# A change to a kernel

A Trainium2 kernel in raw Bass. Each change is traced through the code before it is run; then its result is given, and at the end why.

## The inputs

From the reference program:

~~~python
D_MODEL = 1024
BATCH = 1
SEQ = 256
DEPTH = 1
GLA_HEADS = 4
GLA_DK = D_MODEL // 8
GLA_DV = D_MODEL // 4
GLA_LOWRANK = 16
GLA_GATE_NORM = 16.0
GLA_CHUNK = 64
MOBA_HEADS = 8
MOBA_HD = D_MODEL // 8
MOBA_BLOCK = 256
MOBA_TOPK = 3
MOBA_Q_CHUNK = 16
ROPE_THETA = 500000.0
ROPE_DIM = MOBA_HD // 4
PEER_HEADS = 8
PEER_NKEYS = 128
PEER_N_EXPERTS = PEER_NKEYS * PEER_NKEYS
PEER_DKEY = 256
PEER_TOPK = 16
PEER_TOKEN_CHUNK = 128
DEEPNORM_ALPHA = (2.0 * DEPTH) ** 0.25
DEEPNORM_BETA = (8.0 * DEPTH) ** -0.25
LN_EPS = 1e-5
RMS_EPS = 1e-6
NEG_INF = -1e30
GLA_QK_W = GLA_HEADS * GLA_DK
GLA_V_W = GLA_HEADS * GLA_DV
MOBA_W = MOBA_HEADS * MOBA_HD
IN_SPLITS = (GLA_QK_W, GLA_QK_W, GLA_V_W, GLA_V_W, GLA_LOWRANK, MOBA_W, MOBA_W, MOBA_W, D_MODEL, D_MODEL)
IN_IS_VALUE = (False, False, True, False, False, False, False, True, False, False)
IN_WIDTH = sum(IN_SPLITS)
IN_SPLIT_POINTS = tuple(int(v) for v in np.cumsum(IN_SPLITS)[:-1])
def setup_inputs(seed: int = 0) -> dict:
    key = jax.random.key(seed)
    ks = jax.random.split(key, 16)
    f32 = jnp.float32
    def nrm(k, shape, s):
        return jax.random.normal(k, shape, f32) * s
    col_scale = jnp.concatenate([jnp.full((w,), DEEPNORM_BETA if is_v else 1.0, f32)
                                 for w, is_v in zip(IN_SPLITS, IN_IS_VALUE)])
    return {
        "x": nrm(ks[0], (BATCH, SEQ, D_MODEL), 1.0),
        "w_in": nrm(ks[1], (DEPTH, D_MODEL, IN_WIDTH), D_MODEL ** -0.5) * col_scale,
        "gla_w_decay": nrm(ks[2], (DEPTH, GLA_LOWRANK, GLA_QK_W), GLA_LOWRANK ** -0.5),
        "gla_b_decay": nrm(ks[3], (DEPTH, GLA_QK_W), 0.1),
        "gla_norm_g": 1.0 + nrm(ks[4], (DEPTH, GLA_DV), 0.02),
        "w_out": nrm(ks[5], (DEPTH, D_MODEL, D_MODEL), D_MODEL ** -0.5 * DEEPNORM_BETA),
        "ln1_g": 1.0 + nrm(ks[6], (DEPTH, D_MODEL), 0.02),
        "ln1_b": nrm(ks[7], (DEPTH, D_MODEL), 0.02),
        "peer_w_q": nrm(ks[8], (DEPTH, D_MODEL, PEER_HEADS * PEER_DKEY), D_MODEL ** -0.5),
        "peer_sub_keys": nrm(ks[9], (DEPTH, 2, PEER_NKEYS, PEER_DKEY // 2), (PEER_DKEY // 2) ** -0.5),
        "peer_u": nrm(ks[10], (DEPTH, PEER_N_EXPERTS, D_MODEL), D_MODEL ** -0.5),
        "peer_v": nrm(ks[11], (DEPTH, PEER_N_EXPERTS, D_MODEL), DEEPNORM_BETA),
        "ln2_g": 1.0 + nrm(ks[12], (DEPTH, D_MODEL), 0.02),
        "ln2_b": nrm(ks[13], (DEPTH, D_MODEL), 0.02),
    }
def setup_inputs(seed=0):
    import zlib
    import numpy as np
    out = dict(_drawn_inputs(seed))
    spreads = {}
    factors = {'gla_norm_g': 3.701, 'ln2_g': 2.89, 'ln2_b': 2.747}
    for name, (base, spread) in spreads.items():
        noise = np.random.default_rng([zlib.crc32(name.encode()), seed]).standard_normal(out[name].shape)
        drawn = base * np.exp(spread * noise) if base else spread * noise
        out[name] = __import__('jax').numpy.asarray(drawn.astype(out[name].dtype))
    for name, factor in factors.items():
        out[name] = (out[name] * factor).astype(out[name].dtype)
    return out
~~~

## The kernel

This version passes the check below. Parts that the changes do not touch are left out, as marked.

~~~python
import numpy as np
import concourse.bass as bass
from concourse import mybir
from concourse.alu_op_type import AluOpType as ALU
F32 = mybir.dt.float32
F32R = mybir.dt.float32r
BF16 = mybir.dt.bfloat16
U32 = mybir.dt.uint32
ACT = mybir.ActivationFunctionType
AX = mybir.AxisListType
P = 128
SEQ, D = 256, 1024
NT = SEQ // P
KC = D // P
W = 1024
NS = 4
AHEAD = NS - 1
GH, GDK, GDV, GLR, GC = 4, D // 8, D // 4, 16, 64
NCH = SEQ // GC
GATE_NORM = 16.0
MH, HD = 8, D // 8
# ... lines 22 to 27 left out
CW = 512
ORDER = (("q_b", 1024), ("k_b", 1024), ("v_b", 1024), ("q_a", 512), ("k_a", 512),
         ("v_a", 1024), ("r_a", 1024), ("gate_b", 1024), ("gate_a", 1024))
WIDTH_IN = (("q_a", 512), ("k_a", 512), ("v_a", 1024), ("r_a", 1024), ("lr", 16), ("q_b", 1024),
            ("k_b", 1024), ("v_b", 1024), ("gate_a", 1024), ("gate_b", 1024))
AT = {}
_o = 0
for _n, _w in ORDER:
    AT[_n] = _o
    _o += _w
PW = _o
NCHUNK = PW // CW
TILES_IN = NCHUNK * 4
TILES_OUT = D // P
# ... lines 42 to 44 left out
T_OUT = TILES_IN
T_Q = T_OUT + TILES_OUT
T_U = T_Q + TILES_Q
T_V = T_U + TILES_U
T_END = T_V + TILES_V
DVE_COLS = 3 * W // 4
LOOPED = 6
HEADS = 4 * LOOPED
HEAD_STEPS = dict(transposes=0, qk_copy=1, scores=2, maxima=3, exp=4, probs=5, probs_copy=6,
                  output=7, normalize=8)
GLA_TP, GLA_QK, GLA_WITHIN, GLA_COPIES = 47, (48, 49), 51, 52
# ... lines 56 to 67 stand in the diff
        self.first, self.i, self.per = first, i, per
        self.slot = first % NS
    def plus(self, n):
        return Tile(self.first + n, self.i, self.per)
    def number(self, add=0):
        return self.first + add if self.i is None else self.i * self.per + (self.first + add)
    def round(self, times=1, add=0):
        r = self.first // NS * times + add
        return r if self.i is None else self.i * (self.per // NS * times) + r
class Chain:
# ... lines 78 to 94 left out
    def do(self, ins):
        self.step(ins)
        self.wait()
# ... lines 98 to 100 left out
def hold(eng, sem, value, spare):
    eng.wait_ge(sem, value)
    eng.sem_inc(spare, 1)
def layer(nc, x, xT, w_lr, w_tiles_in, w_tiles_out, w_tiles_q, w_tiles_u, w_tiles_v, w_decay,
# ... lines 105 to 107 left out
    def place(name, shape, dt=F32, alias=None):
        size = int(np.prod(shape[1:])) * (2 if dt is BF16 else 4)
        offset = at[0] if alias is None else alias
        t = nc.alloc_sbuf_tensor_at(name, shape, dt, offset=offset)
        if alias is None:
            at[0] += (size + 31) // 32 * 32
        return t
    ring_at = at[0]
    raw = place("raw", [P, NS, W])
    wlo = place("wlo", [P, NS, W], F32R, alias=ring_at)
    whi = place("whi", [P, NS, W], F32R)
    act_at = at[0]
    ahi = place("ahi", [P, KC, SEQ], F32R)
    alo = place("alo", [P, KC, SEQ], F32R)
    hot_size = BLK * P * 4
    hot_i = [place(f"hot_i{b}", [P, BLK, P], alias=act_at + b * hot_size) for b in range(2)]
    hot_j = [place(f"hot_j{b}", [P, BLK, P], alias=act_at + (2 + b) * hot_size) for b in range(2)]
    xt = place("xt", [P, NT, D])
    ident = place("ident", [P, P])
    keys = place("keys", [P, 2, NK])
    iota = place("iota", [P, P])
# ... lines 129 to 134 stand in the diff
    xraw_at = at[0]
    xraw = place("xraw", [P, KC, SEQ])
    rope_t = place("rope_t", [P, 4, 2 * MH, HALF])
    state = place("state", [P, NCH - 1, GH, GDV], alias=xraw_at)
    g1b = place("g1b", [P, D])
    b1b = place("b1b", [P, D])
# ... lines 141 to 149 left out
    scan_mask = place("scan_mask", [P, SEQ])
# ... lines 151 to 153 left out
    wlr = place("wlr", [P, KC, GLR])
    lrT = place("lrT", [GLR, SEQ])
    wdec = place("wdec", [GLR, GH * GDK])
# ... lines 157 to 195 left out
    hhi = place("hhi", [P, NS, SEQ], F32R)
    hlo = place("hlo", [P, NS, SEQ], F32R)
    g2b = place("g2b", [P, D])
    b2b = place("b2b", [P, D])
    assert at[0] <= nc.sbuf_usable_end, at[0]
    ps = nc.alloc_psum_tensor("ps", [P, 8, CW], F32)
    HID = (2, 3, 4, 5)
    Y_BANKS = (4, 5, 2, 3)
    DS_BANKS = ((4, 5), (6, 7), (4, 5))
    OUTB = (6, 7, 0, 1)
    names = ("raw_full0 raw_full1 raw_full2 raw_full3 in_xT0 in_xT1 in_xT2 in_xT3 in_lr in_x in_small in_ln1 in_ln2 hi_ready "
# ... lines 207 to 214 stand in the diff
    class s:
        pass
    raw_full = [S[f"raw_full{n}"] for n in range(NS)]
    in_xT = [S[f"in_xT{n}"] for n in range(NS)]
    block = nc.Block()
    block.__enter__()
# ... lines 221 to 223 left out
    def _(sp):
        def load(tile, src, wait=True):
            if wait:
                sp.wait_ge(S["tiles_used"], tile.number(1 - NS))
            sp.dma_start(raw[:, tile.slot, :], src).then_inc(raw_full[tile.slot], 16)
        for k in range(NS):
            sp.dma_start(xraw[:, 2 * k:2 * k + 2, :], xT[:, 2 * k:2 * k + 2, :]).then_inc(in_xT[k], 16)
            load(Tile(k), w_tiles_in[k, :, :], wait=False)
        sp.dma_start(wlr[:, :, :], w_lr).then_inc(S["in_lr"], 16)
        for dst, src in ((wdec[:, :], w_decay), (bdec[:, :], b_decay), (rope_c[:, :, :], cos),
                         (rope_s[:, :, :], sin), (keys[:, :, :], keysT),
                         (gnorm[:, :], norm_g.to_broadcast([P, GDV]))):
            sp.dma_start(dst, src).then_inc(S["in_small"], 16)
        for first, n, src, skip in ((0, TILES_IN, w_tiles_in, 1), (T_OUT, TILES_OUT, w_tiles_out, 0),
                                    (T_Q, TILES_Q, w_tiles_q, 0), (T_U, TILES_U, w_tiles_u, 0),
                                    (T_V, TILES_V, w_tiles_v, 0)):
# ... lines 240 to 249 stand in the diff
    def _(pool):
        own = Chain(pool, S["pool_own"], S["spare"])
        def split_lo(tile):
            pool.wait_ge(S["hi_ready"], tile.number(1))
            pool.tensor_tensor(wlo[:, tile.slot, DVE_COLS:], raw[:, tile.slot, DVE_COLS:],
                               whi[:, tile.slot, DVE_COLS:].bitcast(F32), ALU.subtract)\
                .then_inc(S["lo_ready_pool"], 1)
        for m in range(AHEAD):
# ... lines 258 to 263 left out
        own.do(pool.iota(iota[:, :], [[1, P]], base=0, channel_multiplier=0,
                         allow_small_or_imprecise_dtypes=True))
        own.step(pool.memset(scan_mask[:, :].rearrange("p (c t) -> p c t", t=GC)[:, :, 0:1], 0.0))
        own.step(pool.affine_select(out=ident[:, :], in_=ident[:, :], compare_op=ALU.not_equal, fill=1.0,
                                    base=0, pattern=[[-1, P]], channel_multiplier=1))
# ... lines 269 to 272 left out
        own.do(pool.affine_select(out=chunk_mask[:, :], in_=chunk_mask[:, :], compare_op=ALU.is_ge,
                                  fill=0.0, base=0, pattern=[[1, P]], channel_multiplier=-1))
        own.do(pool.memset(chunk_mask[0:GC, GC:P], 0.0))
        pool.sem_inc(S["consts"], 1)
        for m in range(4):
            split_lo(Tile(m + AHEAD))
        pool.dma_start(xt[:, :, :], x.rearrange("(t p) d -> p t d", p=P)).then_inc(S["in_x"], 16)
        pool.dma_start(g1b[:, :], ln1_g.to_broadcast([P, D])).then_inc(S["in_ln1"], 16)
        pool.dma_start(b1b[:, :], ln1_b.to_broadcast([P, D])).then_inc(S["in_ln1"], 16)
        with pool.Fori(1, LOOPED - 2) as i:
            for k in range(4):
                split_lo(Tile(k, i, 4).plus(AHEAD))
        def rope():
            pool.wait_ge(S["in_small"], 96)
            for t in range(NT):
                pool.wait_ge(S[("evac_act", "evac_dve")[t]], 4)
                heads = proj[:, t, 0:2 * D].rearrange("p (h d) -> p h d", d=HD)
# ... lines 290 to 292 left out
                for n, (a, b) in enumerate(((x1, c), (x2, sn), (x1, sn), (x2, c))):
                    own.step(pool.tensor_tensor(rope_t[:, n, :, :], a, b, ALU.mult))
                    if n % 2:
                        yield
                own.wait()
                own.step(pool.tensor_tensor(x1, rope_t[:, 0, :, :], rope_t[:, 1, :, :], ALU.subtract))
                own.do(pool.tensor_tensor(x2, rope_t[:, 2, :, :], rope_t[:, 3, :, :], ALU.add))
                yield
        stretches = rope()
        for m in range(4 * (LOOPED - 2), 4 * LOOPED):
# ... lines 303 to 309 stand in the diff
                    pool.wait_ge(S["gates_f"], 1)
                    r = proj[:, t, AT["r_a"]:AT["r_a"] + D].rearrange("p (h v) -> p h v", v=GDV)
                    pool.tensor_tensor(r, r, gnorm[:, None, :].to_broadcast([P, GH, GDV]), ALU.mult)\
                        .then_inc(S["gates_p"], 1)
                if m == TIMES_GATE_B[t]:
                    pool.wait_ge(S["gates_f"], 2)
                    pool.wait_ge(S["mo_out"], MH)
# ... lines 317 to 325 stand in the diff
                split_lo(Tile(T_Q + k, i, NS).plus(AHEAD))
        def scale_j(n, b, i=None):
            if i is None:
                pool.wait_ge(S["hot_ready"], n + 1)
                if n >= HOTS:
                    pool.wait_ge(S["g_done"], n + 1 - HOTS)
# ... lines 332 to 336 left out
            pool.tensor_tensor(hot_j[b % HOTS][:, 0:POOL_TOKS, :],
                               raw_j[b % HOTS][:, :, 0:POOL_TOKS].rearrange("p j n -> p n j"),
                               g[:, :, None].to_broadcast([P, POOL_TOKS, P]), ALU.mult)\
                .then_inc(S["j_scaled"], 1)
        pool.wait_ge(S["selT_done"], 1)
        pool.wait_ge(S["tiles_used"], T_V)
        for n in range(GB):
            scale_j(n, n)
        with pool.Fori(1, SEQ // BLK // GB) as i:
            for b in range(GB):
                scale_j(None, b, i)
        pool.wait_ge(S["g_used"], SEQ // 8)
        pool.dma_start(g2b[:, :], ln2_g.to_broadcast([P, D])).then_inc(S["in_ln2"], 16)
        pool.dma_start(b2b[:, :], ln2_b.to_broadcast([P, D])).then_inc(S["in_ln2"], 16)
        with pool.Fori(0, TILES_V // NS - 1) as i:
# ... lines 352 to 357 stand in the diff
        def split_hi(tile):
            act.wait_ge(raw_full[tile.slot], tile.round(16, 16))
            act.activation(whi[:, tile.slot, :], raw[:, tile.slot, :], ACT.Copy)\
                .then_inc(S["hi_ready"], 1)
        def evac(c, bank, dst, reg):
            if reg:
                spare_hold(act, S["tiles_used"], c)
            else:
                act.wait_ge(S["tiles_used"], c)
            act.activation(dst, ps[:, bank, :], ACT.Copy).then_inc(S["evac_act"], 1)
        for k in range(NS):
            act.wait_ge(in_xT[k], 16)
            act.activation(ahi[:, 2 * k:2 * k + 2, :], xraw[:, 2 * k:2 * k + 2, :], ACT.Copy)\
                .then_inc(S["act_split_hi"], 1)
            if k < AHEAD:
                split_hi(Tile(k))
        for k in range(8):
# ... lines 375 to 382 stand in the diff
                split_hi(tile.plus(AHEAD))
                if k % 4 == 3:
                    evac(tile.number(1), 2 * (k // 4), proj[:, 0, bass.ds((i * 2 + k // 4) * CW, CW)], True)
        act.wait_ge(S["z_read"], 1)
        z, l = gla[0][:, :, :, :], gla[1][:, :, :, :]
        own.do(act.activation(l, z, ACT.Abs))
        own.do(act.activation(l, l, ACT.Exp, scale=-1.0))
        act.activation(l, l, ACT.Ln, bias=1.0).then_inc(S["gl_l"], 1)
# ... lines 391 to 396 stand in the diff
            if h is not None:
                act.wait_ge(S["mo_max"], h + 1)
                for t, (a, b) in enumerate(((0, P), (P, 3 * P))):
                    act.activation(probs[:, h % 2, a:b], masked[:, h % 2, a:b], ACT.Exp,
                                   bias=nmax[:, h % 2, t:t + 1], scale=scale,
                                   accum_out=rowsum[:, h % 4, t:t + 1]).then_inc(S["mo_exp"], 1)
            h = head_at("qk_copy", m)
            if h is not None:
                act.wait_ge(S["mo_tp"], h + 1)
                act.activation(qk[:, h % 2, :], ps[:, 4, :], ACT.Copy).then_inc(S["mo_qk"], 1)
            if m == SILU:
                act.wait_ge(S["evac_dve"], 12)
                act.wait_ge(S["evac_act"], 12)
                v = proj[:, :, AT["r_a"]:AT["r_a"] + D]
                own.do(act.activation(v, v, ACT.Silu))
                act.sem_inc(S["gates_f"], 1)
            if m == GLA_COPIES:
                act.wait_ge(S["gl_mm"], 1)
                for t in range(NT):
                    act.activation(ksT[:, t, :, :].rearrange("p h d -> p (h d)"), ps[:, 4 + t, :], ACT.Copy)\
                        .then_inc(S["gl_ks"], 1)
            if m == GATE_B:
                act.wait_ge(S["evac_dve"], 14)
                act.wait_ge(S["evac_act"], 14)
                v = proj[:, :, AT["gate_b"]:AT["gate_b"] + D]
                own.do(act.activation(v, v, ACT.Sigmoid))
                act.sem_inc(S["gates_f"], 1)
            for t in range(NT):
                if m == GLA_SSQ[t]:
                    act.wait_ge(S["gl_o"], t + 1)
                    for h in range(GH):
                        own.do(act.activation(square[:, :], gla_banks(t, h), ACT.Square,
                                              accum_out=ssq[:, t * GH + h:t * GH + h + 1]))
                    act.sem_inc(S["gl_ssq"], 1)
                if m == GLA_SQRT[t]:
                    act.wait_ge(S["gl_var"], t + 1)
                    act.activation(rrms[:, t * GH:(t + 1) * GH], ssq[:, t * GH:(t + 1) * GH], ACT.Sqrt)\
                        .then_inc(S["gl_sqrt"], 1)
            if m == GATE_A:
# ... lines 436 to 441 stand in the diff
            if q == 3 and c == LOOPED + 1:
                act.wait_ge(S["gl_sum"], 1)
                own.do(act.activation(gla[1][:, :, :, :], gla[0][:, :, :, :], ACT.Exp,
                                      scale=-1.0 / GATE_NORM))
                own.step(act.activation(gla[0][:, :, :, :], gla[0][:, :, :, :], ACT.Exp,
                                        scale=1.0 / GATE_NORM))
            if q == 3 and c == LOOPED + 2:
                act.activation(gla[3][:, :, :, :], gla[2][:, :, :, :], ACT.Exp, scale=1.0 / GATE_NORM)
# ... lines 450 to 472 stand in the diff
                act.activation(ahi[:, 4 * j:4 * j + 4, t * P:(t + 1) * P],
                               ps[:, 2 + 2 * t + j, :].rearrange("p (k n) -> p k n", n=P), ACT.Copy)\
                    .then_inc(S["act_split_hi"], 1)
        with act.Fori(0, TILES_Q // 4) as i:
            for k in range(4):
                tile = Tile(T_Q + k, i, 4)
                split_hi(tile.plus(AHEAD))
                act.wait_ge(S["tiles_used"], tile.number(1))
                act.activation(qs[:, k % 2, :], ps[:, HID[k], 0:SEQ], ACT.Copy).then_inc(S["q_copied"], 1)
        with act.Fori(0, NT * PH - 1) as i:
            for k in range(8):
                tile = Tile(T_U + k, i, 8)
                if k > 0:
                    split_hi(tile.plus(AHEAD))
                spare_hold(act, S["tiles_used"], tile.number(1))
                act.activation(H[:, bass.ds(i * 8 + k, 1), :].rearrange("p a n -> p (a n)"),
                               ps[:, HID[k % 4], 0:SEQ], ACT.Gelu).then_inc(S["hid_used"], 1)
                if k == 0:
                    split_hi(tile.plus(AHEAD))
        for m in range(T_V - 8, T_V):
            split_hi(Tile(m + AHEAD))
            act.wait_ge(S["tiles_used"], m + 1)
            act.activation(H[:, m - T_U, :], ps[:, HID[m % 4], 0:SEQ], ACT.Gelu).then_inc(S["hid_used"], 1)
            if m == T_V - 4:
                act.wait_ge(S["r_neg"], 1)
                act.activation(gdiff[:, :], gdiff[:, :], ACT.Exp).then_inc(S["r_exp"], 1)
        def scale_hots(n, b, i=None):
# ... lines 500 to 508 left out
            act.activation(gate8[:, b % HOTS, 0:BLK - POOL_TOKS], g, ACT.Copy).then_inc(S["act_own"], 1)
            act.activation(hot_i[b % HOTS][:, :, :], raw_i[b % HOTS][:, :, :].rearrange("p i n -> p n i"), ACT.Copy)
            act.wait_ge(S["act_own"], own.n + n + 1 if i is None else i * GB + (own.n + b + 1))
            for k in range(POOL_TOKS, BLK):
                last = act.activation(hot_j[b % HOTS][:, k, :], raw_j[b % HOTS][:, :, k], ACT.Copy,
                                      scale=gate8[:, b % HOTS, k - POOL_TOKS:k - POOL_TOKS + 1])
            last.then_inc(S["hots_wide"], 1)
        act.wait_ge(S["selT_done"], 1)
        act.wait_ge(S["tiles_used"], T_V)
        for n in range(GB):
            scale_hots(n, n)
        with act.Fori(1, SEQ // BLK // GB) as i:
            for b in range(GB):
                scale_hots(None, b, i)
        def split_h(tile):
            n = tile.number(-T_V)
            if tile.i is None:
                if tile.first - T_V >= NS:
                    act.wait_ge(S["tiles_used"], tile.number(1 - NS))
            else:
                spare_hold(act, S["tiles_used"], tile.number(1 - NS))
            src = H[:, n, :] if tile.i is None else H[:, bass.ds(n, 1), :].rearrange("p a n -> p (a n)")
            act.activation(hhi[:, tile.slot, :], src, ACT.Copy).then_inc(S["w_hi"], 1)
        act.wait_ge(S["g_used"], SEQ // 8)
        for k in range(AHEAD):
            split_h(Tile(T_V + k))
        for k in range(4):
            split_h(Tile(T_V + k + AHEAD))
            split_hi(Tile(T_V + k + AHEAD))
        with act.Fori(1, TILES_V // 4 - 1) as i:
            for k in range(4):
                tile = Tile(T_V + k, i, 4).plus(AHEAD)
                split_h(tile)
                split_hi(tile)
        for m in range(T_END - 4 + AHEAD, T_END):
            split_h(Tile(m))
# ... lines 545 to 552 stand in the diff
        def split_lo(tile):
            dve.wait_ge(S["hi_ready"], tile.number(1))
            dve.tensor_tensor(wlo[:, tile.slot, 0:DVE_COLS], raw[:, tile.slot, 0:DVE_COLS],
                              whi[:, tile.slot, 0:DVE_COLS].bitcast(F32), ALU.subtract)\
                .then_inc(S["lo_ready_dve"], 1)
        for k in range(NS):
            dve.wait_ge(S["act_split_hi"], k + 1)
            dve.tensor_tensor(alo[:, 2 * k:2 * k + 2, :], xraw[:, 2 * k:2 * k + 2, :],
                              ahi[:, 2 * k:2 * k + 2, :].bitcast(F32), ALU.subtract)\
                .then_inc(S["act_split_lo"], 1)
            if k < AHEAD:
                split_lo(Tile(k))
        for k in range(8):
            split_lo(Tile(k + AHEAD))
            if k % 4 == 3:
                dve.wait_ge(S["tiles_used"], k + 1)
                dve.tensor_copy(proj[:, 1, k // 4 * CW:(k // 4 + 1) * CW], ps[:, 2 * (k // 4) + 1, :])\
# ... lines 570 to 572 left out
        for h in range(GH):
            own.step(dve.tensor_scalar(gla[0][:, h, :, :].rearrange("p c t -> p (c t)"),
                                       ps[:, 4 + h // 2, (h % 2) * SEQ:(h % 2 + 1) * SEQ],
                                       bdec[:, h:h + 1], None, ALU.add))
        own.wait()
        dve.sem_inc(S["z_read"], 1)
        with dve.Fori(1, LOOPED // 2) as i:
# ... lines 580 to 583 left out
                    spare_hold(dve, S["tiles_used"], tile.number(1))
                    dve.tensor_copy(proj[:, 1, bass.ds((i * 2 + k // 4) * CW, CW)],
                                    ps[:, 2 * (k // 4) + 1, :]).then_inc(S["evac_dve"], 1)
        def decay_sums():
# ... lines 588 to 609 left out
            dve.sem_inc(S["gl_sum"], 1)
        scale = HD ** -0.5
# ... lines 612 to 623 left out
        def y(t, half):
            z = proj[:, t, AT["r_a"] + half * CW:AT["r_a"] + (half + 1) * CW]
            yb = proj[:, t, half * CW:(half + 1) * CW]
            own.do(dve.tensor_tensor(z, z, proj[:, t, AT["gate_a"] + half * CW:AT["gate_a"] + (half + 1) * CW],
                                     ALU.mult))
            dve.tensor_tensor(yb, yb, z, ALU.add).then_inc(S["y_ready"], 1)
        for m in range(4 * LOOPED, T_OUT):
# ... lines 631 to 665 left out
            if m == GLA_STATE[0]:
                dve.wait_ge(S["gl_ds"], 1)
                own.do(dve.tensor_copy(state[:, 0, :, :].rearrange("p (b h) v -> p b (h v)", b=2), ps[:, 4:6, :]))
                dve.sem_inc(S["gl_state"], 1)
            for n in range(1, NCH - 1):
                if m == GLA_STATE[n]:
# ... lines 672 to 679 left out
                    dve.sem_inc(S["gl_state"], 1)
            for t in range(NT):
                four = slice(t * GH, (t + 1) * GH)
                if m == GLA_VAR[t]:
                    dve.wait_ge(S["gl_ssq"], t + 1)
                    dve.tensor_scalar(ssq[:, four], ssq[:, four], 1.0 / GDV, RMS_EPS, ALU.mult, ALU.add)\
                        .then_inc(S["gl_var"], 1)
                if m == GLA_RMS[t]:
                    dve.wait_ge(S["gl_sqrt"], t + 1)
                    own.do(dve.reciprocal(rrms[:, four], rrms[:, four]))
                    dve.wait_ge(S["gates_p"], t + 1)
                    for h in range(GH):
                        f = proj[:, t, AT["r_a"] + h * GDV:AT["r_a"] + (h + 1) * GDV]
                        own.step(dve.scalar_tensor_tensor(out=f, in0=gla_banks(t, h),
                                                          scalar=rrms[:, t * GH + h:t * GH + h + 1], in1=f,
                                                          op0=ALU.mult, op1=ALU.mult))
                    own.wait()
            if m == Y_HALF:
                dve.wait_ge(S["gates_p"], 2 * NT)
                dve.wait_ge(S["gate_a_ready"], 1)
                for t in range(NT):
                    y(t, 0)
            split_lo(Tile(m + AHEAD))
            if c == LOOPED + 1 or c == LOOPED and q == 3:
                next(sums, None)
            if q == 3 and c < NCHUNK - 2:
# ... lines 706 to 721 stand in the diff
                    xs = xt[:, t, half * CW:(half + 1) * CW]
                    own.step(dve.scalar_tensor_tensor(out=xs, in0=xs, scalar=ALPHA, in1=ps[:, banks[2 * t + half], :],
                                                      op0=ALU.mult, op1=ALU.add))
                own.wait()
                for half in range(2):
                    own.step(dve.bn_stats(stats[:, t, half, :], xt[:, t, half * CW:(half + 1) * CW]))
                own.wait()
                own.do(dve.bn_aggr(mv[:, t, :], stats[:, t, :, :].rearrange("p a b -> p (a b)")))
                dve.tensor_scalar(rstd[:, t:t + 1], mv[:, t, 1:2], LN_EPS, None, ALU.add)\
                    .then_inc(S["ln_var"], 1)
            def apply(t):
                dve.wait_ge(S["ln_sqrt"], NT * n + t + 1)
                own.do(dve.reciprocal(rstd[:, t:t + 1], rstd[:, t:t + 1]))
                halves = [slice(half * CW, (half + 1) * CW) for half in range(2)]
                for cols in halves:
                    own.step(dve.scalar_tensor_tensor(out=xt[:, t, cols], in0=xt[:, t, cols], scalar=mv[:, t, 0:1],
                                                      in1=g[:, cols], op0=ALU.subtract, op1=ALU.mult))
                own.wait()
                for cols in halves:
                    dve.scalar_tensor_tensor(out=xt[:, t, cols], in0=xt[:, t, cols], scalar=rstd[:, t:t + 1],
# ... lines 742 to 760 stand in the diff
                split_lo(tile.plus(AHEAD))
                spare_hold(dve, S["sc_done"], i * 4 + (k + 1))
                dst = H[:, SC:NK, :].rearrange("p (t h) n -> p t (h n)", t=NT)
                dve.tensor_copy(dst[:, :, bass.ds(i * (4 * NK) + k * NK, NK)],
                                ps[:, k % 2, 0:2 * NK].rearrange("p (t k) -> p t k", t=NT))\
                    .then_inc(S["sc_copied"], 1)
        def routing(i):
            dve_max, dve_idx = dve.max, dve.max_index
            own.do(dve.tensor_copy(s_cur[:, :, :].rearrange("p a k -> p (a k)"),
                                   H[:, bass.ds(i + SC, 1), :].rearrange("p a n -> p (a n)")))
            for a in range(2):
                own.do(dve_max(top[:, a, 0:8], s_cur[:, a, :]))
                own.step(dve_idx(topi[:, a, 0:8], top[:, a, 0:8], s_cur[:, a, :]))
                own.do(dve.match_replace(s_cut[:, a, :], top[:, a, 0:8], s_cur[:, a, :], LOWEST))
                yield
                own.do(dve_max(top[:, a, 8:16], s_cut[:, a, :]))
                own.do(dve_idx(topi[:, a, 8:16], top[:, a, 8:16], s_cut[:, a, :]))
            yield
            own.step(dve.tensor_copy(topf[:, :, :], topi[:, :, :]))
            own.do(dve.tensor_tensor(cand[:, :, :], top[:, 0, :, None].to_broadcast([P, TOPK, TOPK]),
                                     top[:, 1, None, :].to_broadcast([P, TOPK, TOPK]), ALU.add))
            c1, c2 = (x[:, :, :].rearrange("p a b -> p (a b)") for x in (cand, cand_cut))
            own.do(dve_max(best[:, 0:8], c1))
            own.step(dve_idx(pos[:, 0:8], best[:, 0:8], c1))
            own.do(dve.match_replace(c2, best[:, 0:8], c1, LOWEST))
# ... lines 786 to 833 left out
        def into_h(n, b, i=None):
# ... lines 835 to 841 left out
            dve.tensor_tensor(hv, hv, g, ALU.mult).then_inc(S["g_used"], 1)
        steps = routing(NT * PH - 1)
        for k in range(8):
# ... lines 845 to 848 left out
            if k == 3:
# ... lines 850 to 853 left out
                dve.sem_inc(S["r_neg"], 1)
            if k == 4:
                dve.wait_ge(S["r_exp"], 1)
# ... lines 857 to 860 left out
                dve.sem_inc(S["sel_done"], 1)
            if k == 6:
# ... lines 863 to 865 left out
                dve.sem_inc(S["selT_done"], 1)
# ... lines 867 to 870 left out
        dve.wait_ge(S["hid_used"], TILES_U)
# ... lines 872 to 879 left out
        def split_h(tile):
# ... lines 881 to 884 left out
            else:
                dve.wait_ge(S["w_hi"], tile.number(1 - T_V))
# ... lines 887 to 891 left out
        for k in range(4):
            split_h(Tile(T_V + k + AHEAD))
            split_lo(Tile(T_V + k + AHEAD))
        with dve.Fori(1, TILES_V // 4 - 1) as i:
            for k in range(4):
                tile = Tile(T_V + k, i, 4).plus(AHEAD)
                split_h(tile)
                split_lo(tile)
        for m in range(T_END - 4 + AHEAD, T_END):
            split_h(Tile(m))
            split_lo(Tile(m))
        dve.wait_ge(S["in_ln2"], 32)
        layer_norm((0, 1, 2, 3), 1, g2b[:, :], b2b[:, :], T_END, "out_ready")
    @block.tensor
    def _(pe):
        def tile_ready(tile):
            pe.wait_ge(S["lo_ready_dve"], tile.number(1))
            pe.wait_ge(S["lo_ready_pool"], tile.number(1))
# ... lines 910 to 913 left out
        def project(tile, c2, q):
            tile_ready(tile)
            for t in range(NT):
                for kk in range(2):
                    k = 2 * q + kk
                    cols = slice(kk * CW, (kk + 1) * CW)
# ... lines 920 to 934 stand in the diff
            last = pe.matmul(ps[:, 4 + h // 2, (h % 2) * SEQ:(h % 2 + 1) * SEQ],
                             wdec[:, h * GDK:(h + 1) * GDK], lrT[:, :], start=True, stop=True)
        last.then_inc(S["z_done"], 1)
        with pe.Fori(1, LOOPED // 2) as i:
            for c in range(2):
                pe.wait_ge(S["evac_act"], i * 2 + (c - 1))
                pe.wait_ge(S["evac_dve"], i * 2 + (c - 1))
                for q in range(4):
                    project(Tile(4 * c + q, i, 8), c, q)
        def turn(dst, src):
            return pe.transpose(dst, src, ident[:, :])
        def head_transposes(h):
# ... lines 947 to 949 left out
            for n, part in enumerate((0, D)):
                for t in range(NT):
                    last = turn(ps[:, 4, (2 * n + t) * P:(2 * n + t + 1) * P],
                                proj[:, t, part + h * HD:part + (h + 1) * HD])
# ... lines 954 to 1000 left out
        def gla_increment(c):
# ... lines 1002 to 1005 left out
            else:
                pe.wait_ge(S["gl_state"], 1)
# ... lines 1008 to 1013 left out
        def gla_output(t):
            pe.wait_ge(S["gl_state"], t + 2)
            for h in range(GH):
                v = AT["v_a"] + h * GDV
                bank = ((6, 7), (4, 5))[t][h // 2]
                cols = slice((h % 2) * GDV, (h % 2 + 1) * GDV)
                last = pe.matmul(ps[:, bank, cols], attT[:, t, h, :], proj[:, t, v:v + GDV], start=True,
                                 stop=False, skip_group_check=True)
                for c in (2 * t, 2 * t + 1):
                    if c > 0:
                        rows = slice((c % 2) * GC, (c % 2 + 1) * GC)
                        last = pe.matmul(ps[rows, bank, cols], flat(3, h)[:, c * GC:(c + 1) * GC],
                                         state[:, c - 1, h, :], start=False, stop=True, skip_group_check=True)
            last.then_inc(S["gl_o"], 1)
        for m in range(4 * LOOPED, T_OUT):
# ... lines 1029 to 1032 left out
            project(Tile(m), c % 2, q)
# ... lines 1034 to 1039 left out
                gla_transposes()
            if m == GLA_WITHIN:
                gla_within()
            for n in range(NCH - 1):
                if m == GLA_DS[n]:
                    gla_increment(n)
# ... lines 1046 to 1052 stand in the diff
                    for t in range(NT):
                        k = 2 * b + kk
# ... lines 1055 to 1060 stand in the diff
                last = three(ps[:, OUTB[2 * t + half], :], ahi[:, k, t * P:(t + 1) * P], alo[:, k, t * P:(t + 1) * P],
# ... lines 1062 to 1067 stand in the diff
            out_half(tile, k, 0)
            out_half(tile, k, 1).then_inc(S["tiles_used"], 1)
        pe.wait_ge(S["act_split_lo"], NS + 4)
        for t in range(NT):
            for k in range(TILES_OUT - TAIL, TILES_OUT):
                tile = Tile(T_OUT + k)
                tile_ready(tile)
                last = out_half(tile, k, t)
                if t == 1:
                    last.then_inc(S["tiles_used"], 1)
            if t == 0:
# ... lines 1079 to 1085 stand in the diff
        pe.wait_ge(S["act_split_lo"], NS + 8)
        def by_tokens(tile, bank):
            tile_ready(tile)
            for k in range(KC):
                cols = slice(k * P, (k + 1) * P)
                o = ps[:, bank, 0:SEQ]
                wh, wl = whi[:, tile.slot, cols], wlo[:, tile.slot, cols]
                last = three(o, wh, wl, ahi[:, k, :], alo[:, k, :], k == 0, k == KC - 1)
            last.then_inc(S["tiles_used"], 1)
        def scores(k, i=None):
            if i is None:
                pe.wait_ge(S["q_copied"], k + 1)
                if k >= 2:
                    pe.wait_ge(S["sc_copied"], k - 1)
            else:
                pe.wait_ge(S["q_copied"], i * 4 + (k + 1))
                pe.wait_ge(S["sc_copied"], i * 4 + (k - 1))
# ... lines 1103 to 1105 left out
            last.then_inc(S["sc_done"], 1)
        by_tokens(Tile(T_Q), HID[0])
        for k in range(4):
            by_tokens(Tile(T_Q + k + 1), HID[(k + 1) % 4])
# ... lines 1110 to 1116 left out
        with pe.Fori(1, TILES_U // 4 - 1) as i:
            for k in range(4):
                pe.wait_ge(S["hid_used"], i * 4 + (k - 3))
                by_tokens(Tile(T_U + k, i, 4), HID[k])
        for m in range(T_V - 4, T_V):
# ... lines 1122 to 1128 left out
            pe.wait_ge(S["hid_used"], m - T_U - 3)
# ... lines 1130 to 1143 left out
        pe.wait_ge(S["hid_used"], TILES_U)
# ... lines 1145 to 1149 left out
        def values(tile, t, start, stop):
            tok = slice(t * P, (t + 1) * P)
            for half in range(2):
                cols = slice(half * CW, (half + 1) * CW)
# ... lines 1154 to 1160 left out
        def values_ready(tile):
            pe.wait_ge(S["w_lo"], tile.number(1 - T_V))
            tile_ready(tile)
        for k in range(4):
            values_ready(Tile(T_V + k))
            values(Tile(T_V + k), 0, k == 0, False)
            values(Tile(T_V + k), 1, k == 0, False).then_inc(S["tiles_used"], 1)
        with pe.Fori(1, TILES_V // 4 - 1) as i:
            for k in range(4):
# ... lines 1170 to 1172 left out
                values(tile, 1, False, False).then_inc(S["tiles_used"], 1)
        for m in range(T_END - 4, T_END - TAIL):
            values_ready(Tile(m))
            values(Tile(m), 0, False, False)
            values(Tile(m), 1, False, False).then_inc(S["tiles_used"], 1)
        for t in range(NT):
            for m in range(T_END - TAIL, T_END):
                values_ready(Tile(m))
                last = values(Tile(m), t, False, m == T_END - 1)
                if t == 1:
                    last.then_inc(S["tiles_used"], 1)
# ... lines 1184 to 1230 left out
~~~

## The check

Each version is built for the chip and then run in the instruction-level simulator with its race detector on. The run must end, and the outputs must be finite and agree with the reference within bounds. A version can fail by a data race, a semaphore race, a deadlock, NaN or inf, wrong values, a read of memory that it has not written, or a refusal by the build. The simulator fills memory that was never written with NaN and refuses most reads of bytes that still belong to an earlier tile.

## Change 1, to the kernel above

~~~diff
--- before.py
+++ after.py
@@ -56,12 +56,13 @@
 SILU, TIMES_NORM = 49, (51, 52)
 GLA_DS, GLA_STATE, GLA_OUT, GLA_SSQ, GLA_VAR = (53, 54, 55), (54, 55, 56), (56, 57), (57, 58), (58, 59)
 GLA_SQRT, GLA_RMS = (59, 60), (60, 61)
-GATE_B, TIMES_GATE_B, GATE_A, Y_HALF = 56, (58, 59), 60, 62
+GATE_B, TIMES_GATE_B, GATE_A, Y_HALF = 56, (57, 58), 60, 61
 TAIL = 3
 BLK = 8
 HOTS = 2
 GB = 4
 POOL_TOKS = 6
+Y_LATE = 2
 LAG = 3
 class Tile:
     def __init__(self, first, i=None, per=0):
@@ -129,6 +130,7 @@
     stats = place("stats", [P, NT, 2, 6])
     mv = place("mv", [P, NT, 2])
     rstd = place("rstd", [P, NT])
+    shift = place("shift", [P, 1])
     gate_warm = place("gate_warm", [P, 1])
     work_at = at[0]
     proj = place("proj", [P, NT, PW])
@@ -207,8 +209,8 @@
              "lo_ready_dve lo_ready_pool tiles_used evac_act evac_dve consts act_split_hi "
              "act_split_lo lr_done lr_copied z_done z_read roped mo_tp mo_qk mo_s mo_max mo_exp "
              "mo_pt mo_ptc mo_o mo_out gl_l gl_sum gl_exp gl_tp gl_qk gl_mm gl_ks gl_att gl_ds "
-             "gl_state gl_o gl_ssq gl_var gl_sqrt gates_f gates_p gate_a_ready y_ready y_tp out_done ln_var "
-             "ln_sqrt ln_half ln_pool ln_done x1_tp q_copied sc_done sc_copied hid_used r_neg r_exp "
+             "gl_state gl_o gl_ssq gl_var gl_sqrt gates_f gates_p gate_a_ready y_ready y_tp out_done ln_var ln_shift ln_scaled ln_times_g "
+             "ln_sqrt ln_half ln_pool ln_done x1_tp ln_done0 out_ready0 q_copied sc_done sc_copied hid_used r_neg r_exp "
              "half_done sel_done sel_tp selT_done iota8_ready hot_ready j_scaled hots_wide g_done g_used w_hi w_lo v_done out_ready "
              "stored dve_own pool_own act_own spare ").split()
     S = {n: nc.alloc_semaphore(n) for n in names}
@@ -240,10 +242,10 @@
             with sp.Fori(skip, n // NS) as i:
                 for k in range(NS):
                     load(Tile(first + k, i, NS), src[bass.ds(i * NS + k, 1), :, :].rearrange("a p n -> p (a n)"))
-        for t in range(NT):
+        for t, ready in enumerate(("out_ready0", "out_ready")):
             for half in range(2):
                 cols = slice(half * CW, (half + 1) * CW)
-                sp.wait_ge(S["out_ready"], 2 * t + half + 1)
+                sp.wait_ge(S[ready], half + 1)
                 sp.dma_start(out[t * P:(t + 1) * P, cols], xt[:, t, cols]).then_inc(S["stored"], 16)
         sp.wait_ge(S["stored"], 32 * NT)
     @block.gpsimd
@@ -303,7 +305,11 @@
             split_lo(Tile(m + AHEAD))
             next(stretches, None)
         pool.sem_inc(S["roped"], 1)
-        for m in range(4 * LOOPED, T_Q):
+        def ln_bias(b, done):
+            for half in range(2):
+                cols = slice(half * CW, (half + 1) * CW)
+                pool.tensor_tensor(xt[:, 0, cols], xt[:, 0, cols], b[:, cols], ALU.add).then_inc(S[done], 1)
+        for m in range(4 * LOOPED, T_Q - AHEAD):
             split_lo(Tile(m + AHEAD))
             for t in range(NT):
                 if m == TIMES_NORM[t]:
@@ -317,9 +323,18 @@
                     yb = proj[:, t, 0:D]
                     pool.tensor_tensor(yb, yb, proj[:, t, AT["gate_b"]:AT["gate_b"] + D], ALU.mult)\
                         .then_inc(S["gates_p"], 1)
+        for k in range(AHEAD):
+            tile = Tile(T_Q + k)
+            pool.wait_ge(S["hi_ready"], tile.number(1))
+            pool.tensor_tensor(wlo[:, tile.slot, :], raw[:, tile.slot, :], whi[:, tile.slot, :].bitcast(F32),
+                               ALU.subtract).then_inc(S["lo_ready_pool"], 1)
+            if k == 0:
+                pool.wait_ge(S["in_ln1"], 32)
+                pool.wait_ge(S["ln_times_g"], 1)
+                ln_bias(b1b, "ln_done0")
         for m in range(T_Q, T_Q + 4):
             split_lo(Tile(m + AHEAD))
-        pool.wait_ge(S["ln_done"], 2 * NT)
+        pool.wait_ge(S["ln_done"], 2)
         pool.tensor_copy(iota8[:, :, :], iota[:, :, None].to_broadcast([P, P, BLK])).then_inc(S["iota8_ready"], 1)
         with pool.Fori(1, (T_V - T_Q) // NS) as i:
             for k in range(NS):
@@ -352,6 +367,10 @@
             for k in range(NS):
                 split_lo(Tile(T_V + k, i, NS).plus(AHEAD))
         split_lo(Tile(T_END - 1))
+        pool.wait_ge(S["in_ln2"], 32)
+        pool.wait_ge(S["ln_scaled"], 2)
+        own.do(pool.tensor_tensor(xt[:, 0, :], xt[:, 0, :], g2b[:, :], ALU.mult))
+        ln_bias(b2b, "out_ready0")
     @block.scalar
     def _(act):
         own = Chain(act, S["act_own"], S["spare"])
@@ -375,8 +394,9 @@
             split_hi(Tile(k + AHEAD))
             if k % 4 == 3:
                 evac(k + 1, 2 * (k // 4), proj[:, 0, k // 4 * CW:(k // 4 + 1) * CW], False)
-        act.wait_ge(S["lr_done"], 1)
-        act.activation(lrT[:, :], ps[0:GLR, 4, 0:SEQ], ACT.Copy).then_inc(S["lr_copied"], 1)
+            if k == 4:
+                act.wait_ge(S["lr_done"], 1)
+                act.activation(lrT[:, :], ps[0:GLR, 4, 0:SEQ], ACT.Copy).then_inc(S["lr_copied"], 1)
         with act.Fori(1, LOOPED // 2) as i:
             for k in range(8):
                 tile = Tile(k, i, 8)
@@ -391,6 +411,11 @@
         scale = HD ** -0.5
         def gla_banks(t, h):
             return ps[:, ((6, 7), (4, 5))[t][h // 2], (h % 2) * GDV:(h % 2 + 1) * GDV]
+        def gate_a_rest():
+            act.wait_ge(S["tiles_used"], T_OUT)
+            for t in range(NT):
+                act.activation(proj[:, t, AT["gate_a"] + CW:AT["gate_a"] + D], ps[:, 2 + t, :], ACT.Sigmoid)\
+                    .then_inc(S["gate_a_ready"], 1)
         for m in range(4 * LOOPED, T_OUT):
             c, q = divmod(m, 4)
             h = head_at("exp", m)
@@ -436,6 +461,8 @@
                 act.wait_ge(S["tiles_used"], T_OUT - 4)
                 act.activation(proj[:, :, AT["gate_a"]:AT["gate_a"] + CW], ps[:, 0:2, :], ACT.Sigmoid)\
                     .then_inc(S["gate_a_ready"], 1)
+            if m == T_OUT - 1:
+                gate_a_rest()
             split_hi(Tile(m + AHEAD))
             if q == 3 and c < NCHUNK - 2:
                 evac(m + 1, 2 * (c % 2), proj[:, 0, c * CW:(c + 1) * CW], False)
@@ -450,23 +477,30 @@
                 act.activation(gla[4][:, :, :, :], gla[4][:, :, :, :], ACT.Exp, scale=1.0 / GATE_NORM)
                 act.activation(elast[:, :, :, None], gla[2][:, :, :, GC - 1:GC], ACT.Exp,
                                scale=1.0 / GATE_NORM).then_inc(S["gl_exp"], 1)
-        act.wait_ge(S["tiles_used"], T_OUT)
-        for t in range(NT):
-            act.activation(proj[:, t, AT["gate_a"] + CW:AT["gate_a"] + D], ps[:, 2 + t, :], ACT.Sigmoid)\
-                .then_inc(S["gate_a_ready"], 1)
-        for b in range(4):
+        def ln_sqrt(n, t):
+            act.wait_ge(S["ln_var"], NT * n + t + 1)
+            act.activation(rstd[:, t:t + 1], rstd[:, t:t + 1], ACT.Sqrt).then_inc(S["ln_sqrt"], 1)
+        def layer_norm(n, t):
+            ln_sqrt(n, t)
+            act.wait_ge(S["ln_shift"], n + 1)
+            act.activation(xt[:, t, :], xt[:, t, :], ACT.Identity, bias=shift[:, :], scale=rstd[:, t:t + 1])\
+                .then_inc(S["ln_scaled"], 1)
+        def y_high(b):
             act.wait_ge(S["y_tp"], b + 1)
             act.activation(ahi[:, 2 * b:2 * b + 2, :].rearrange("p k n -> p (k n)"), ps[:, Y_BANKS[b], :],
                            ACT.Copy).then_inc(S["act_split_hi"], 1)
+        y_high(0)
+        y_high(1)
         for k in range(TILES_OUT):
             split_hi(Tile(T_OUT + k + AHEAD))
-            if k == 0:
+            if k == Y_LATE - 1:
+                y_high(2)
+                y_high(3)
                 own.do(act.activation(gate_warm[:, :], ident[:, 0:1], ACT.Sqrt))
-        def ln_sqrt(n, t):
-            act.wait_ge(S["ln_var"], NT * n + t + 1)
-            act.activation(rstd[:, t:t + 1], rstd[:, t:t + 1], ACT.Sqrt).then_inc(S["ln_sqrt"], 1)
-        for t in range(NT):
-            ln_sqrt(0, t)
+            if k == TILES_OUT - 2:
+                layer_norm(0, 0)
+            if k == TILES_OUT - 1:
+                ln_sqrt(0, 1)
         for t in range(NT):
             for j in range(2):
                 act.wait_ge(S["x1_tp"], 2 * t + j + 1)
@@ -545,8 +579,8 @@
             split_hi(Tile(m))
         own.n += SEQ // BLK
         own.do(act.activation(gate_warm[:, :], ident[:, 0:1], ACT.Sqrt))
-        for t in range(NT):
-            ln_sqrt(1, t)
+        layer_norm(1, 0)
+        ln_sqrt(1, 1)
     @block.vector
     def _(dve):
         own = Chain(dve, S["dve_own"], S["spare"])
@@ -706,16 +740,22 @@
                 dve.wait_ge(S["tiles_used"], m + 1)
                 dve.tensor_copy(proj[:, 1, c * CW:(c + 1) * CW], ps[:, 2 * (c % 2) + 1, :])\
                     .then_inc(S["evac_dve"], 1)
-        for t in range(NT):
-            dve.wait_ge(S["gate_a_ready"], t + 2)
-            y(t, 1)
-        for b in range(4):
+        def y_low(b):
             dve.wait_ge(S["act_split_hi"], NS + b + 1)
             dve.tensor_tensor(alo[:, 2 * b:2 * b + 2, :].rearrange("p k n -> p (k n)"), ps[:, Y_BANKS[b], :],
                               ahi[:, 2 * b:2 * b + 2, :].rearrange("p k n -> p (k n)").bitcast(F32),
                               ALU.subtract).then_inc(S["act_split_lo"], 1)
-        for k in range(TILES_OUT):
+        y_low(0)
+        for t in range(NT):
+            dve.wait_ge(S["gate_a_ready"], t + 2)
+            y(t, 1)
+        y_low(1)
+        for k in range(TILES_OUT - AHEAD):
             split_lo(Tile(T_OUT + k + AHEAD))
+            if k == Y_LATE - 1:
+                y_low(2)
+                y_low(3)
+        dve.sem_inc(S["lo_ready_dve"], AHEAD)
         def layer_norm(banks, n, g, b, tiles, done):
             def total(t):
                 for half in range(2):
@@ -742,19 +782,28 @@
                                              in1=b[:, cols], op0=ALU.mult, op1=ALU.add).then_inc(S[done], 1)
             dve.wait_ge(S["half_done"], n + 1)
             total(0)
-            apply(0)
+            dve.wait_ge(S["ln_sqrt"], NT * n + 1)
+            own.do(dve.reciprocal(rstd[:, 0:1], rstd[:, 0:1]))
+            dve.scalar_tensor_tensor(out=shift[:, :], in0=mv[:, 0, 0:1], scalar=-1.0, in1=rstd[:, 0:1],
+                                     op0=ALU.mult, op1=ALU.mult).then_inc(S["ln_shift"], 1)
+            if n == 0:
+                dve.wait_ge(S["ln_scaled"], 1)
+                dve.tensor_tensor(xt[:, 0, :], xt[:, 0, :], g, ALU.mult).then_inc(S["ln_times_g"], 1)
             dve.wait_ge(S["tiles_used"], tiles)
             total(1)
+            if n == 0:
+                x1_low(0)
             apply(1)
-        dve.wait_ge(S["in_x"], 16)
-        dve.wait_ge(S["in_ln1"], 32)
-        layer_norm(OUTB, 0, g1b[:, :], b1b[:, :], T_Q, "ln_done")
-        for t in range(NT):
+        def x1_low(t):
             for j in range(2):
                 dve.wait_ge(S["act_split_hi"], NS + 4 + 2 * t + j + 1)
                 part = (slice(None), slice(4 * j, 4 * j + 4), slice(t * P, (t + 1) * P))
                 dve.tensor_tensor(alo[part], ps[:, 2 + 2 * t + j, :].rearrange("p (k n) -> p k n", n=P),
                                   ahi[part].bitcast(F32), ALU.subtract).then_inc(S["act_split_lo"], 1)
+        dve.wait_ge(S["in_x"], 16)
+        dve.wait_ge(S["in_ln1"], 32)
+        layer_norm(OUTB, 0, g1b[:, :], b1b[:, :], T_Q, "ln_done")
+        x1_low(1)
         with dve.Fori(0, TILES_Q // 4) as i:
             for k in range(4):
                 tile = Tile(T_Q + k, i, 4)
@@ -920,15 +969,15 @@
                     last = three(ps[:, 2 * c2 + t, :], ahi[:, k, t * P:(t + 1) * P], alo[:, k, t * P:(t + 1) * P],
                                  whi[:, tile.slot, cols], wlo[:, tile.slot, cols], k == 0, k == KC - 1)
             last.then_inc(S["tiles_used"], 1)
-        for c in range(2):
-            for q in range(4):
-                if c == 0:
-                    pe.wait_ge(S["act_split_lo"], q + 1)
-                project(Tile(4 * c + q), c, q)
+        for q in range(4):
+            pe.wait_ge(S["act_split_lo"], q + 1)
+            project(Tile(q), 0, q)
         pe.wait_ge(S["in_lr"], 16)
         for c in range(KC):
             last = pe.matmul(ps[0:GLR, 4, 0:SEQ], wlr[:, c, :], xraw[:, c, :], start=c == 0, stop=c == KC - 1)
         last.then_inc(S["lr_done"], 1)
+        for q in range(4):
+            project(Tile(4 + q), 1, q)
         pe.wait_ge(S["in_small"], 96)
         pe.wait_ge(S["lr_copied"], 1)
         for h in range(GH):
@@ -1046,7 +1095,7 @@
             for t in range(NT):
                 if m == GLA_OUT[t]:
                     gla_output(t)
-        for half in range(2):
+        def turn_y(half):
             pe.wait_ge(S["y_ready"], NT * (half + 1))
             for b in (2 * half, 2 * half + 1):
                 for kk in range(2):
@@ -1055,6 +1104,7 @@
                         last = turn(ps[:, Y_BANKS[b], (kk * NT + t) * P:(kk * NT + t + 1) * P],
                                     proj[:, t, k * P:(k + 1) * P])
                 last.then_inc(S["y_tp"], 1)
+        turn_y(0)
         def out_half(tile, k, t):
             for half in range(2):
                 cols = slice(half * CW, (half + 1) * CW)
@@ -1062,6 +1112,8 @@
                              whi[:, tile.slot, cols], wlo[:, tile.slot, cols], k == 0, k == KC - 1)
             return last
         for k in range(TILES_OUT - TAIL):
+            if k == Y_LATE:
+                turn_y(1)
             pe.wait_ge(S["act_split_lo"], NS + k // 2 + 1)
             tile = Tile(T_OUT + k)
             tile_ready(tile)
@@ -1079,7 +1131,7 @@
                 last.then_inc(S["half_done"], 1)
         for t in range(NT):
             for j in range(2):
-                pe.wait_ge(S["ln_done"], 2 * t + j + 1)
+                pe.wait_ge(S[("ln_done0", "ln_done")[t]], j + 1)
                 for k in range(4):
                     last = turn(ps[:, 2 + 2 * t + j, k * P:(k + 1) * P], xt[:, t, (4 * j + k) * P:(4 * j + k + 1) * P])
                 last.then_inc(S["x1_tp"], 1)
~~~

### Trace

1. The diff, in order.
 - Constants: `TIMES_GATE_B` (57, 58), `Y_HALF` 61, new `Y_LATE` 2.
 - New SBUF tile `shift` [P, 1], and semaphores `ln_shift`, `ln_scaled`, `ln_times_g`, `ln_done0`, `out_ready0`.
 - SP: output stores wait on `out_ready0` for t=0 and `out_ready` for t=1.
 - Pool: splits tiles T_Q..T_Q+2 over the full width, adds biases to `xt[:, 0]`, waits `ln_done` 2, and does the final multiply by `g2b`.
 - ACT: `lrT` copy at k=4; `gate_a_rest` at m=T_OUT-1; `y_high` split in two; normalization of t=0.
 - DVE: `y_low` split in two; three fewer `split_lo` calls, replaced by `dve.sem_inc(S["lo_ready_dve"], AHEAD)`; `shift`, the multiply by `g`, and `x1_low(0)` before `apply(1)`.
 - PE: low-rank matmuls between chunks 0 and 1; `turn_y(1)` at k=2; x1 transposes wait on `ln_done0` or `ln_done`.

2. Numbers. PW is 7·1024 + 2·512 = 8192, so NCHUNK is 16, T_OUT is 64 and T_Q is 72. NS is 4 and AHEAD is 3.

3. Can the low-rank move hang? PE projects tiles 0..3, waits `in_lr` 16, and writes bank 4. ACT at k=4 first splits tile 7, whose load needs `tiles_used` 4, then waits `lr_done`. SP issues the `wlr` load before any load that waits. The decay matmuls overwrite bank 4 only after `lr_copied`. No cycle.

4. Gate timing. ACT raises `gates_f` to 2 at m=56, before Pool's m=57, and Pool still waits for it and for `mo_out`. At m=61 DVE runs `GLA_RMS[1]`, ends it with `own.wait()`, then waits `gates_p` 4 and `gate_a_ready` 1 before `y(t, 0)`. Both are supplied earlier on the other queues. Ordered.

5. Does `gate_a_rest` at m=63 block its own producer? It waits `tiles_used` 64. Tile 63 was split at m=60, so PE finishes it without tile 66. DVE's `split_lo` of tile 66 merely comes later, and `y(t, 0)` was already issued at m=61. No cycle.

6. Banks around the y transposes. `turn_y(0)` writes banks 4 and 5 after `y_ready` 2, which follows DVE's reads of those banks. `out_half` for k=0 writes 6, 7, 0, 1 after `act_split_lo` 5; that increment is behind `gate_a_ready` 1 and the RMS reads. `turn_y(1)` writes 2 and 3 after `y_ready` 4, hence after both late sigmoids. ACT writes `ahi` only after `tiles_used` 64. For k=2 and k=3 PE needs `act_split_lo` 6, for k=4 it needs 7, and the tail needs 8; DVE gives these in that order.

7. Slots in the tail. Tiles 69, 70, 71 serve t=0, then `half_done`, then t=1 with increments. ACT at k=6 splits tile 73, whose load needs `tiles_used` 70, so `layer_norm(0, 0)` comes after PE has used tile 69 for t=1. PE needs nothing from the normalization for that. At k=7 tile 74 needs `tiles_used` 71. No hang.

8. Normalization of t=0. `total(0)` ends with `ln_var` 1; ACT gives `ln_sqrt` 1; DVE's reciprocal is waited by `own.do`; `shift` is written and raises `ln_shift`. ACT then reads `xt`, `rstd` and `shift`. DVE waits `ln_scaled` 1 and multiplies by `g`; Pool waits `ln_times_g` and `in_ln1` 32, and adds `b1b`. For n=1 the thresholds are `ln_var` 3, `ln_sqrt` 3, `ln_shift` 2, `ln_scaled` 2. The second write of `shift` follows DVE's wait on the first `ln_scaled`. Pool's `g2b` multiply is closed with `own.do`. Operands are SBUF for Pool, and [P, 1] scale and bias are legal for ACT.

9. Does `x1_low(0)` before `apply(1)` hang? It needs ACT's `act_split_hi` 9 and 10. ACT first needs `ln_var` 2, issued by `total(1)` before it, and `x1_tp` 1, 2, which need only `ln_done0` 1, 2 from Pool. The alo writes are behind `tiles_used` 72. `ln_done` 2 now counts only t=1 and still implies all earlier DVE work. The stores likewise use one producer per semaphore.

10. Pool's full-width split. For k=0, 1, 2 it handles tiles 72, 73, 74 in slots 0, 1, 2 after `hi_ready` 73, 74, 75. Each refill needed PE's use of tile 68, 69 or 70, so nobody still reads that `wlo`. Pool raises `lo_ready_pool` to 75, and PE waits on it, so the bytes in DVE's old columns are covered. Next is tile 75, and both engines resume there.

11. The bulk increment. DVE's loop is now k=0..4, ending with `split_lo(Tile(71))`, whose `tensor_tensor` raises `lo_ready_dve` from 71 to 72 on completion. Directly behind stands `dve.sem_inc(S["lo_ready_dve"], AHEAD)`, with no `own.wait()` between. Is the +3 ordered after that completion? The Trainium skill's PSUM page says a standalone semaphore operation is a sequencer instruction, which waits only for dispatch of earlier engine instructions, not completion. So the count can go 71 → 74 while tile 71's subtraction is in flight.

12. Who waits there? PE's `tile_ready(Tile(71))` waits `lo_ready_dve` ≥ 72. It can be met by DVE's +1 or by the +3. In the second case PE reads `wlo[:, 3, 0:768]` while DVE writes it in place over `raw`. `lo_ready_pool` 72 covers only columns 768 up. Does PE reach tile 71 late enough by some wait? Before it stand tiles 69 and 70 and `act_split_lo` 8. The latter was raised by `y_low(3)` at k=1, before tiles 69 to 71 were split, so it does not cover this one.

13. Comparison with the other printed `sem_inc` lines: `z_read` follows `own.wait()`, while `consts`, the first `gl_state` and `gates_f` follow `own.do`; each signals finished work. The increments to `spare` announce nothing. This new one shares its semaphore with an unfinished increment that PE waits for.

14. Forecast. Ring reuse, banks and the normalization hand-offs close. What remains is the wait for 72, which two unordered increments can meet, with a possible early read of `wlo` slot 3 behind it. The semaphore race is expected to be met first. The doubt is whether the detector takes a same-queue `sem_inc` as ordered behind the earlier completion; if so, the version likely passes.

Verdict before the run: it fails with a semaphore race (chance of passing: 45 in 100).

### Result

The version failed with a semaphore race.

~~~text
SemaphoreRace: DVE (I-1928) increments semaphore 114:lo_ready_dve from 72 to 75 and is not ordered after PE (I-3749)'s wait for it >= 70, which can be met by DVE (I-1923) (incremented it to 70) and also by this update: on hardware the wait may pass after either.
~~~

## Trying a fix

Step 11 found this unordered +3. The message shows it as DVE I-1928, from 72 to 75, against PE I-3749's wait for 70, tile 69's, rather than step 12's 72. The added `dve.sem_inc` needs a completion wait first.

~~~diff
--- before.py
+++ after.py
@@ -756,4 +756,5 @@
                 y_low(2)
                 y_low(3)
+        dve.wait_ge(S["lo_ready_dve"], T_Q)
         dve.sem_inc(S["lo_ready_dve"], AHEAD)
         def layer_norm(banks, n, g, b, tiles, done):
~~~

DVE's own splits of tiles 0 to 71 bring the count to exactly 72, so the new wait passes only after tile 71's subtraction completes. The +3 is then ordered behind every increment that PE's waits for 70, 71 and 72 count. The wait needs nothing from later code, so it adds no deadlock, and the totals stay as they were. The remaining risk is a second fault in the reordered normalization or in left-out lines that the first race hid. Chance of passing: 85 in 100.

The patched version passed the check.

The pass confirms that a wait for DVE's own 72 orders the +3 well enough for the checker; the patched version was not run on a chip. It cures the fault: all increments that PE's waits up to 72 count have then landed. DVE gives up issuing past this point while tile 71's subtraction runs; the bulk increment and Pool's full-width splits stay.

## Why change 1 failed

The rule is the semaphore's: an increment that a wait did not count is safe when it is ordered after the wait, or after the increments that the wait counted. The bare `dve.sem_inc` had neither order. Before the change, each +1 for tiles 72 to 74 came from a completing DVE subtraction.

By the Trainium skill's PSUM page a chip could be harmed: PE could read `wlo` columns 0 to 767 while DVE writes them. No chip run is shown.

The trace in hindsight. The predicted failure and its kind came true, at odds that had left passing 45 in 100. Steps 11 and 12 decided it: a bare +3 behind an unfinished +1, with PE waiting on the same semaphore. Step 12 worked the case through a later tile than the one that the checker named; the same increment can meet both waits, so the cause is the same and the reach wider.

Step 13's comparison takes in only the first `gl_state`; the lines before its second `sem_inc` are not printed. Its list is also incomplete: it passes over the printed `sem_inc` lines of `roped`, `gl_ssq`, `gl_sum`, `r_neg`, `sel_done` and `selT_done`, and for the last four the lines just before them are left out.

Step 14's doubt is settled for the checker: sharing a queue with the earlier increments did not order the +3, while a wait for their completion did. The patched version's pass found no fault in the hand-offs of steps 3 to 10 in that run.

To carry over. When a bare `sem_inc` shares a semaphore with completion increments, as where one bulk increment replaces the per-tile ones, check each of the consumer's waits that does not count it. Ordering the `sem_inc` after the increments that the wait counts, or after the wait itself, makes it safe; standing later in the same queue gave neither order here.
